# A change to a kernel

A Trainium2 kernel in Tile for eight cores. Each change is traced through the code before it is run; then its result is given, and at the end why.

## The inputs

From the reference program:

~~~python
D_MODEL = 1024
BATCH = 1
SEQ = 512
DEPTH = 1
D_MIX = D_MODEL
MLSTM_WIDTH = D_MIX // 2
MLSTM_HEADS = 4
MLSTM_HEAD_DIM = MLSTM_WIDTH // MLSTM_HEADS
MLSTM_CHUNK = 64
CONV_WIDTH = 4
POOL_WIDTH = D_MIX - MLSTM_WIDTH
POOL_WINDOWS = (2, 4, 8, 16)
POOL_GROUPS = len(POOL_WINDOWS)
POOL_GROUP_DIM = POOL_WIDTH // POOL_GROUPS
N_IN = 4 * MLSTM_WIDTH + 2 * MLSTM_HEADS + POOL_WIDTH
N_EXPERTS = 32
TOP_K = 4
D_FF = D_MODEL
SWIGLU_LIMIT = 7.0
SWIGLU_ALPHA = 1.702
EXPERT_BLOCK = 128
EPS = 1e-5
kernel_name = "hybrid_mlstm_pool_moe_block"
_drawn_inputs = setup_float32
def setup_float32(seed: int = 0) -> dict:
    key = jax.random.key(0)
    ks = jax.random.split(key, 20)
    f32 = jnp.float32
    L_, D, E, F, H = DEPTH, D_MODEL, N_EXPERTS, D_FF, MLSTM_HEADS
    nrm = lambda k, shape, s: jax.random.normal(k, shape, f32) * s
    x = jax.random.normal(ks[0], (BATCH, SEQ, D), f32)
    norm1_g = 1.0 + nrm(ks[1], (L_, D), 0.02)
    w_in = nrm(ks[2], (L_, D, N_IN), D ** -0.5)
    ig_b = nrm(ks[3], (L_, H), 0.1)
    fg_b = jnp.broadcast_to(jnp.linspace(3.0, 6.0, H, dtype=f32), (L_, H)) + nrm(ks[4], (L_, H), 0.1)
    conv_w = nrm(ks[5], (L_, CONV_WIDTH, 2 * MLSTM_WIDTH), CONV_WIDTH ** -0.5)
    head_norm_g = 1.0 + nrm(ks[6], (L_, MLSTM_WIDTH), 0.02)
    pool_w = nrm(ks[7], (L_, POOL_GROUPS, POOL_GROUP_DIM, POOL_GROUP_DIM), POOL_GROUP_DIM ** -0.5)
    pool_scale = 1.0 + nrm(ks[8], (L_, POOL_WIDTH), 0.02)
    w_out = nrm(ks[9], (L_, D_MIX, D), D_MIX ** -0.5)
    norm2_g = 1.0 + nrm(ks[10], (L_, D), 0.02)
    w_router = nrm(ks[11], (L_, D, E), D ** -0.5)
    b_router = nrm(ks[12], (L_, E), 0.01)
    w_gate = nrm(ks[13], (L_, E, D, F), D ** -0.5)
    b_gate = nrm(ks[14], (L_, E, F), 0.01)
    w_up = nrm(ks[15], (L_, E, D, F), D ** -0.5)
    b_up = nrm(ks[16], (L_, E, F), 0.01)
    w_down = nrm(ks[17], (L_, E, F, D), F ** -0.5)
    b_down = nrm(ks[18], (L_, E, D), 0.01)
    normf_g = 1.0 + nrm(ks[19], (D,), 0.02)
    return {"x": x, "norm1_g": norm1_g, "w_in": w_in, "ig_b": ig_b, "fg_b": fg_b,
            "conv_w": conv_w, "head_norm_g": head_norm_g, "pool_w": pool_w,
            "pool_scale": pool_scale, "w_out": w_out, "norm2_g": norm2_g,
            "w_router": w_router, "b_router": b_router, "w_gate": w_gate,
            "b_gate": b_gate, "w_up": w_up, "b_up": b_up, "w_down": w_down,
            "b_down": b_down, "normf_g": normf_g}
def setup_float32(seed=0):
    import zlib
    import numpy as np
    out = dict(_drawn_inputs(seed))
    spreads = {}
    factors = {'ig_b': 64.0,
     'head_norm_g': 2.67,
     'b_router': 2.748,
     'b_gate': 25.351,
     'b_up': 26.509,
     'b_down': 24.212,
     'normf_g': 22.781,
     'pool_scale': 2.836}
    for name, (base, spread) in spreads.items():
        noise = np.random.default_rng([zlib.crc32(name.encode()), seed]).standard_normal(out[name].shape)
        drawn = base * np.exp(spread * noise) if base else spread * noise
        out[name] = __import__('jax').numpy.asarray(drawn.astype(out[name].dtype))
    for name, factor in factors.items():
        out[name] = (out[name] * factor).astype(out[name].dtype)
    return out
def setup_inputs():
    return {k: jnp.asarray(v).astype(jnp.bfloat16) for k, v in setup_float32(0).items()}
~~~

## The kernel

This version passes the check below. Parts that the changes do not touch are left out, as marked.

~~~python
import numpy as np
import ml_dtypes
from concourse import bass, mybir
from concourse import replica_groups as groups
F32 = mybir.dt.float32
BF = mybir.dt.bfloat16
ALU = mybir.AluOpType
ACT = mybir.ActivationFunctionType
GROUP = [list(range(8))]
EPS = 1e-5
CAP = 128
WINDOWS = (2, 4, 8, 16)
def input_shard_spec():
    e8 = ("core_a", "core_b", "hbm")
    h4 = ("core_a", "core_b")
    return {
        "ig_b": (None, h4), "fg_b": (None, h4), "head_norm_g": (None, h4),
        "pool_w": (None, h4, None, None), "pool_scale": (None, h4),
        "w_gate": (None, e8, None, None), "b_gate": (None, e8, None),
        "w_up": (None, e8, None, None), "b_up": (None, e8, None),
        "w_down": (None, e8, None, None),
    }
def _tables():
    i = np.arange(128)
    ident = np.eye(128, dtype=np.float32)
    upper = (i[:, None] <= i[None, :]).astype(np.float32)
    pair = ((i[:, None] % 64) == (i[None, :] % 64)).astype(np.float32)
# ... lines 28 to 48 left out
def kernel(tc, ins, outs):
    nc = tc.nc
    ve, sc, pe, gp, sp = nc.vector, nc.scalar, nc.tensor, nc.gpsimd, nc.sync
# ... lines 52 to 58 left out
    pid = sp.partition_id()
# ... lines 60 to 65 left out
    with ExitStack() as top:
        cp = top.enter_context(tc.sbuf_pool(name="const", bufs=1))
        wp = top.enter_context(tc.sbuf_pool(name="wexp", bufs=8))
        pp = top.enter_context(tc.psum_pool(name="ps", bufs=8))
        def bank(name):
            return pp.tile([128, 512], F32, name=name, tag="ps")
        def bank16(name):
            return pp.tile([128, 1024], BF, name=name, tag="ps")
        c32 = cp.tile([128, 640], F32, name="c32")
        c16 = cp.tile([128, 640], BF, name="c16")
        ones16 = cp.tile([128, 128], BF, name="ones16")
        ident, upper, pair, ones32, maskneg = (c32[:, k * 128:(k + 1) * 128] for k in range(5))
        ident16, upper16, pair16, ustrict, iota = (c16[:, k * 128:(k + 1) * 128] for k in range(5))
        vecs = cp.tile([128, 96], F32, name="vecs")
# ... lines 80 to 83 left out
        core = cp.tile([128, 2], F32, name="core")
        igb = cp.tile([128, 1], BF, name="igb")
        fgb = cp.tile([128, 1], BF, name="fgb")
        mhalf = cp.tile([128, 4], F32, name="mhalf")
        x2b = cp.tile([128, 512], F32, name="x2b")
        gfrow = cp.tile([128, 512], BF, name="gfrow")
        gall = cp.tile([128, 8, 32], BF, name="gall")
        h2all = cp.tile([128, 8, 512], BF, name="h2all")
        junkw = cp.tile([128, 512], BF, name="junkw")
# ... lines 93 to 96 left out
        dummy = cp.tile([1, 1], F32, name="dummy")
# ... lines 98 to 101 left out
        xh = wp.tile([128, 8, 1024], BF, name="xh", tag="w")
        x_sb = xh[:, 0:4, :]
        hT = xh[:, 4:8, :].rearrange("p a (b t) -> p (a b) t", b=2)
        stage = mp.tile([18, 128], BF, name="stage")
        stage2 = mp.tile([64, 128], BF, name="stage2")
        gst = mp.tile([8, 128], BF, name="gst")
        sp.dma_start(out=c16[:, 0:128], in_=b16d[:, 0:128])
        sp.dma_start(out=x_sb[:, 0, :], in_=x[0:128, :])
        sp.dma_start(out=gst[:], in_=ins["norm1_g"][0].rearrange("(k p) -> k p", p=128))
# ... lines 111 to 113 left out
        w_vu = mp.tile([128, 8, 258], BF, name="w_vu")
        w_q = mp.tile([128, 8, 128], BF, name="w_q")
        w_k = mp.tile([128, 8, 128], BF, name="w_k")
        w_o = mp.tile([128, 8, 128], BF, name="w_o")
        wg8 = mp.tile([128, 8, 8], BF, name="wg8")
        w_inr = w_in.rearrange("(k p) c -> p k c", p=128)
        sp.dma_start(out=wg8[:], in_=w_inr[:, :, 2048:2056])
        sp.dma_start(out=w_vu[:, :, 0:128], in_=w_inr[:, :, bass.ds(h * 128 + 1024, 128)])
        sp.dma_start(out=w_vu[:, :, 128:256], in_=w_inr[:, :, bass.ds(h * 128 + 2056, 128)])
        sp.dma_start(out=c16[:, 128:640], in_=b16d[:, 128:640])
        sp.dma_start(out=w_k[:], in_=w_inr[:, :, bass.ds(h * 128 + 512, 128)])
        sp.dma_start(out=w_q[:], in_=w_inr[:, :, bass.ds(h * 128, 128)])
        sp.dma_start(out=igb[:], in_=ins["ig_b"][:, :].to_broadcast([128, 1]))
        sp.dma_start(out=fgb[:], in_=ins["fg_b"][:, :].to_broadcast([128, 1]))
        sp.dma_start(out=stage[8:12, :], in_=ins["conv_w"][0][:, bass.ds(h * 128, 128)])
        sp.dma_start(out=stage[12:16, :], in_=ins["conv_w"][0][:, bass.ds(h * 128 + 512, 128)])
        sp.dma_start(out=stage[16:17, :], in_=ins["head_norm_g"][:, :])
        sp.dma_start(out=stage[17:18, :], in_=ins["pool_scale"][:, :])
        sp.dma_start(out=w_o[:], in_=w_inr[:, :, bass.ds(h * 128 + 1536, 128)])
        sp.dma_start(out=core[:], in_=cored[bass.ds(pid, 1), :, :].rearrange("o p c -> (o p) c"))
        bpool = mp.tile([128, 512], BF, name="bpool")
        sp.dma_start(out=bpool[:], in_=poold[bass.ds(h, 1), :, :].rearrange("o p c -> (o p) c"))
        poolw = mp.tile([128, 128], BF, name="poolw")
        sp.dma_start(out=poolw[:], in_=ins["pool_w"][0, 0])
        w_out = wp.tile([128, 8, 1024], BF, name="w_out", tag="w")
# ... lines 139 to 143 left out
        x_mine = mp.tile([128, 512], BF, name="x_mine")
        g2row = mp.tile([128, 512], BF, name="g2row")
        wr16 = mp.tile([128, 8, 32], BF, name="wr16")
        brow = mp.tile([128, 32], BF, name="brow")
        bdn = mp.tile([32, 1024], BF, name="bdn")
        def later(d):
            tc.add_manual_dep(d.ins, norm_done.ins.name, mybir.DependencyInfo(
                mybir.DependencyClass.Sync, mybir.DependencyReason.DATA), reason="norm scale first")
        def small_loads():
            for hf in range(2):
                cols = slice(hf * 512, hf * 512 + 512)
                rows = slice(hf * 64, hf * 64 + 64)
                later(gp.dma_start(out=x_mine[rows, :], in_=x[bass.ds(pid_g64, 64), cols]))
                later(gp.dma_start(out=g2row[rows, :], in_=ins["norm2_g"][0:1, cols].to_broadcast([64, 512])))
                later(gp.dma_start(out=gfrow[rows, :], in_=ins["normf_g"][cols].unsqueeze(0).to_broadcast([64, 512])))
            later(gp.dma_start(out=wr16[:], in_=ins["w_router"][0].rearrange("(k p) e -> p k e", p=128)))
            later(gp.dma_start(out=brow[:], in_=ins["b_router"][:, :].to_broadcast([128, 32])))
            later(gp.dma_start(out=stage2[0:32, :], in_=ins["b_gate"][0].rearrange("e (k p) -> (e k) p", p=128)))
            later(gp.dma_start(out=stage2[32:64, :], in_=ins["b_up"][0].rearrange("e (k p) -> (e k) p", p=128)))
            later(gp.dma_start(out=bdn[:], in_=ins["b_down"][0]))
        W = {}
        stream = []
        def stream_load(dst, src, ahead=4):
            d = sp.dma_start(out=dst, in_=src)
            if len(stream) >= ahead:
                tc.add_manual_dep(d.ins, stream[-ahead].ins.name, mybir.DependencyInfo(
                    mybir.DependencyClass.Sync, mybir.DependencyReason.DATA), reason="few loads in flight")
            stream.append(d)
        for e in range(4):
            for step, nm in enumerate(("w_gate", "w_up", "w_down")):
                t = wp.tile([128, 8, 1024], BF, name=f"{nm}{e}", tag="w")
# ... lines 175 to 183 left out
                else:
                    for q in range(2):
                        for k in range(0, 8, 4):
                            for f in range(2):
                                cs = slice(f * 512 + q * 256, f * 512 + q * 256 + 256)
                                stream_load(t[:, k:k + 4, cs], src[:, k:k + 4, cs])
        pe_order = ExitStack()
        pe_order.enter_context(tc.manual_schedule(engines={mybir.EngineType.PE}))
        gp.tensor_copy(c32[:, 0:384], c16[:, 0:384])
        gp.tensor_scalar(maskneg, upper16, -1.0, 1e30, ALU.add, ALU.mult)
        def warm(n):
            wps = bank("warm")
            for _ in range(n):
                pe.matmul(wps[:], junkw[:, 0:128], junkw[:], start=True, stop=True)
        ss = mp.tile([128, 4], F32, name="ss")
        rs = mp.tile([128, 4], F32, name="rs")
        for tt in range(4):
            tps = bank16("tps")
            for k in range(8):
                pe.transpose(tps[:, k * 128:(k + 1) * 128], x_sb[:, tt, k * 128:(k + 1) * 128], ident16)
            if tt == 0:
                vps = bank16("vps")
                pe.transpose(vps[:, 0:8], gst[:], ident16[0:8, 0:8])
                ve.tensor_copy(vecs[:, 0:8], vps[:, 0:8])
            ve.tensor_tensor(hT[:, :, tt * 128:(tt + 1) * 128], tps[:].rearrange("p (k t) -> p k t", k=8),
                             g1.unsqueeze(2).to_broadcast([128, 8, 128]), ALU.mult)
            junk = mp2.tile([128, 1024], BF, name="junk", tag="th")
            sc.activation(junk[:], x_sb[:, tt, :], ACT.Square, accum_out=ss[:, tt:tt + 1])
            gp.tensor_scalar(ss[:, tt:tt + 1], ss[:, tt:tt + 1], 1.0 / 1024, EPS, ALU.mult, ALU.add)
            norm_done = gp.tensor_tensor(rs[:, tt:tt + 1], ss[:, tt:tt + 1], mhalf[:, 0:1], ALU.pow)
        warm(6)
        ve.tensor_copy(w_vu[:, :, 256:257], wg8[:, :, bass.ds(h_v, 1)])
        ve.tensor_copy(w_vu[:, :, 257:258], wg8[:, :, bass.ds(h_v + 4, 1)])
        vu = mp.tile([128, 4, 260], BF, name="vu")
        gz = mp.tile([128, 2, 4], F32, name="gz")
# ... lines 219 to 230 left out
        rb = mp.tile([128, 512], F32, name="rb")
        vps1 = bank16("vps1")
        pe.transpose(vps1[:, 0:18], stage[:], ident16[0:18, 0:18])
        ve.tensor_copy(vecs[:, 8:18], vps1[:, 8:18])
        def proj(w, name):
            ps = bank(name)
            for k in range(8):
                pe.matmul(ps[:], w[:, k, :], hT[:, k, :], start=k == 0, stop=k == 7)
            return ps
        diag = mp.tile([128, 2, 4, 128], BF, name="diag")
        for n, tap in ((1, ck), (0, cq)):
            for j in range(4):
                ve.tensor_scalar(diag[:, n, j, :], ident16, tap[:, j:j + 1], None, ALU.mult)
        pres = {}
        for n, w in ((1, w_k), (0, w_q)):
            pres[n] = mp.tile([128, 515], BF, name=f"pre{n}")
            gp.memset(pres[n][:, 0:3], 0.0)
        zi = mp.tile([128, 4], F32, name="zi")
        nf = mp.tile([128, 4], F32, name="nf")
        nfb = mp.tile([128, 1], F32, name="nfb")
        gp.tensor_scalar(nfb[:], fgb[:], -1.0, None, ALU.mult)
        sc.activation(nf[:], gz[:, 1, :], ACT.Softplus, bias=nfb[:], scale=-1.0)
        ve.tensor_scalar(zi[:], gz[:, 0, :], igb[:], None, ALU.add)
        sc.copy(rb[:], rbp[:])
        for tt in range(4):
            sc.activation(vu[:, tt, :].rearrange("p (a c) -> p a c", a=2)[:, :, 0:128],
                          vups[tt][:, 0:256].rearrange("p (a c) -> p a c", a=2), ACT.Copy, scale=rs[:, tt:tt + 1])
        small_loads()
        kps = proj(w_k, "kps")
# ... lines 260 to 262 left out
        bps = bank("bps")
        pe.matmul(bps[:, 0:4], upper, nf[:], start=True, stop=False)
        for t0 in range(3):
            pe.matmul(bps[:, t0 + 1:4], ones32, nf[:, t0:t0 + 1].to_broadcast([128, 3 - t0]), start=False, stop=t0 == 2)
        b_sb = mp.tile([128, 4], F32, name="b_sb")
        a_sb = mp.tile([128, 4], F32, name="a_sb")
        ve.tensor_tensor(a_sb[:], zi[:], bps[:, 0:4], ALU.add)
        ve.tensor_copy(b_sb[:], bps[:, 0:4])
        aps = bank("aps")
        pe.transpose(aps[0:4, 0:128], a_sb[:], ident)
        mrow = mp.tile([4, 128], F32, name="mrow")
        negrow = mp.tile([4, 128], F32, name="negrow")
        gp.memset(negrow[:], -1e30)
        ve.tensor_tensor_scan(mrow[:], aps[0:4, 0:128], negrow[:], -1e30, ALU.max, ALU.max)
        def conv(n, s_name):
            cps = bank("cps")
            for j in range(4):
                pe.matmul(cps[:], diag[:, n, j, :], pres[n][:, j:j + 512], start=j == 0, stop=j == 3)
            th = mp2.tile([128, 512], F32, name="th")
            sc.activation(th[:], cps[:], ACT.Tanh, scale=0.5)
            s = mp.tile([128, 512], BF, name=s_name)
            ve.scalar_tensor_tensor(s[:], th[:], 1.0, cps[:], ALU.add, ALU.mult)
            return s
        ks = conv(1, "ks")
# ... lines 287 to 291 left out
        carry = mp.tile([128, 4], F32, name="carry")
# ... lines 293 to 295 left out
        mb = mp.tile([128, 512], F32, name="mb")
        for tt in range(4):
            ve.tensor_scalar(mb[:, tt * 128:(tt + 1) * 128], mbp[:, tt * 128:(tt + 1) * 128], carry[:, tt:tt + 1], None, ALU.max)
        emm = mp.tile([128, 4], F32, name="emm")
        leps = mp.tile([128, 1], F32, name="leps")
        gp.memset(leps[:], float(np.log(EPS)))
        ve.tensor_tensor(emm[:], mcol[:, 0:4], carry[:], ALU.max)
        ve.tensor_tensor(emm[:], emm[:], b_sb[:], ALU.subtract)
        qs = conv(0, "qs")
        sc.activation(emm[:], emm[:], ACT.Exp, bias=leps[:], scale=-2.0)
        ops = proj(w_o, "ops")
        kscale = 0.25 * 128 ** -0.5
        sb = []
        for st in range(4):
            n = 512 - 128 * st
            em = mp2.tile([128, 512], F32, name="em")
            dm = mp2.tile([128, 128], F32, name="dm")
            ve.tensor_tensor(dm[:], maskneg, mb[:, st * 128:(st + 1) * 128], ALU.subtract)
            sc.activation(em[:, 0:128], dm[:], ACT.Exp, bias=a_sb[:, st:st + 1])
            if n > 128:
                sc.activation(em[:, 128:n], mb[:, (st + 1) * 128:512], ACT.Exp, bias=a_sb[:, st:st + 1], scale=-1.0)
            sps = bank("sps")
            pe.matmul(sps[:, 0:n], ks[:, st * 128:(st + 1) * 128], qs[:, st * 128:512], start=True, stop=True)
            s = mp.tile([128, n], BF, name=f"sb{st}")
            ve.scalar_tensor_tensor(s[:], sps[:, 0:n], kscale, em[:, 0:n], ALU.mult, ALU.mult)
            sb.append(s)
        og = mp.tile([128, 512], F32, name="og")
        ve.tensor_tensor(og[:], ops[:], rb[:], ALU.mult)
        sc.activation(og[:], og[:], ACT.Tanh, scale=0.5)
        hg = mp.tile([128, 1], F32, name="hg")
        ve.tensor_scalar(hg[:], hng, core[:, 1:2], 0.5, ALU.mult, ALU.mult)
        gp.tensor_scalar(og[:], og[:], 1.0, hg[:], ALU.add, ALU.mult)
        plp = bank("plp")
        for tt in range(4):
            sl = plp[:, tt * 128:(tt + 1) * 128]
            if tt == 0:
                pe.matmul(sl, vu[:, 0, 130:258], bpool[:, 256:384], start=True, stop=False)
                pe.matmul(sl, vu[:, 0, 130:258], bpool[:, 384:512], start=False, stop=True)
            else:
                pe.matmul(sl, vu[:, tt, 130:258], bpool[:, 0:128], start=True, stop=False)
                pe.matmul(sl, vu[:, tt - 1, 130:258], bpool[:, 128:256], start=False, stop=True)
        pooled = mp.tile([128, 512], BF, name="pooled")
        sc.copy(pooled[:], plp[:])
        psj = mp.tile([128, 1], F32, name="psj")
        ve.tensor_scalar(psj[:], psc, core[:, 0:1], None, ALU.mult)
        ypj = mp.tile([128, 512], F32, name="ypj")
        mxp = bank("mxp")
        pe.matmul(mxp[:], poolw[:], pooled[:], start=True, stop=True)
        sc.activation(ypj[:], mxp[:], ACT.Copy, scale=psj[:])
        stats = mp.tile([128, 4, 6], F32, name="stats")
        aggr = mp.tile([128, 4, 2], F32, name="aggr")
        dd = mp.tile([128, 4], F32, name="dd")
        tvar = mp.tile([128, 4], F32, name="tvar")
        nums = []
        for pr in range(2):
# ... lines 351 to 356 left out
            nums.append(nps)
            c2 = slice(pr * 2, pr * 2 + 2)
            sc.activation(dd[:, c2], nps[:].rearrange("p (i c) -> p i c", i=2)[:, :, 128], ACT.Square, scale=EPS ** 0.5)
            for i in range(2):
                tt = pr * 2 + i
# ... lines 362 to 365 left out
            for i in range(2):
                tt = pr * 2 + i
                ve.scalar_tensor_tensor(tvar[:, tt:tt + 1], dd[:, tt:tt + 1], emm[:, tt:tt + 1], aggr[:, tt, 1:2],
                                        ALU.max, ALU.add)
            gp.tensor_tensor(tvar[:, c2], tvar[:, c2], mhalf[:, 0:2], ALU.pow)
        nb = mp.tile([128, 4], F32, name="nb")
        ysrc = cp.tile([128, 8, 64], BF, name="ysrc")
        ytmp = mp2.tile([128, 512], F32, name="ytmp", tag="th")
        yps = bank16("yps")
        ysf = ysrc[:].rearrange("p s t -> p (s t)")
        for pr in range(2):
            c2 = slice(pr * 2, pr * 2 + 2)
            ve.scalar_tensor_tensor(nb[:, pr * 2 + 1:pr * 2 + 2], aggr[:, pr * 2 + 1, 0:1], -1.0,
                                    tvar[:, pr * 2 + 1:pr * 2 + 2], ALU.mult, ALU.mult)
            for i in range(2):
                tt = pr * 2 + i
                yn = mp2.tile([128, 128], BF, name="yn", bufs=4)
# ... lines 383 to 385 left out
                else:
                    sc.activation(yn[:], src, ACT.Identity, bias=nb[:, tt:tt + 1], scale=tvar[:, tt:tt + 1])
                pe.transpose(yps[:, tt * 128:(tt + 1) * 128], yn[:], ident16)
            hs = slice(pr * 256, pr * 256 + 256)
            ve.tensor_tensor(ytmp[:, hs], yps[:, hs], og[:, hs], ALU.mult)
            ve.tensor_tensor(ysf[:, hs], ytmp[:, hs], ypj[:, hs], ALU.add)
        yT = cp.tile([128, 8, 64], BF, name="yT")
        with tc.collective(replica_groups=GROUP, shared_outs=[yT[:]], sems=1) as cc:
            inc = cc.remote_dma_broadcast_einops(yT[:], ysrc[:], remote_sem=cc.sems[0], rearrange="R p S f -> S p R f")
            cc.wait_inc(cc.sems[0], inc, acquire=[yT[:]])
        xps = bank("xps")
        pe.matmul(xps[:], ident16, x_mine[:], start=True, stop=False)
        vps2 = bank16("vps2")
        pe.transpose(vps2[:, 0:64], stage2[:], ident16[0:64, 0:64])
        ve.tensor_copy(vecs[:, 26:90], vps2[:, 0:64])
        warm(8)
        for r in range(8):
            for hf in range(2):
                pe.matmul(xps[hf * 64:hf * 64 + 64, :], yT[:, r, :], w_out[:, r, hf * 512:hf * 512 + 512],
                          start=False, stop=r == 7)
        junk2 = mp2.tile([128, 512], BF, name="junk2", tag="th")
        ss2 = mp.tile([128, 2], F32, name="ss2")
        xg = mp.tile([128, 512], F32, name="xg")
        xhi = mp.tile([128, 512], BF, name="xhi")
        xlo = mp.tile([128, 512], BF, name="xlo")
        ve.tensor_tensor(xhi[:], xps[:], g2row[:], ALU.mult)
        sc.activation(junk2[:], xps[:], ACT.Square, accum_out=ss2[:, 0:1])
        ve.tensor_tensor(xg[:], xps[:], g2row[:], ALU.mult)
        ve.tensor_tensor(xlo[:], xg[:], xhi[:], ALU.subtract)
        pps = bank("pps")
        pe.matmul(pps[:, 0:1], pair, ss2[:, 0:1], start=True, stop=True)
        ve.tensor_scalar(ss2[:, 1:2], pps[:, 0:1], 1.0 / 1024, EPS, ALU.mult, ALU.add)
        r2 = mp.tile([128, 1], F32, name="r2")
        gp.tensor_tensor(r2[:], ss2[:, 1:2], mhalf[:, 0:1], ALU.pow)
        hsrc = cp.tile([128, 512], BF, name="hsrc")
        xT2 = mp.tile([128, 4, 2, 2, 64], BF, name="xT2")
        warm(3)
        for n, src in enumerate((xhi, xlo)):
            tp = bank16("tx")
            for c in range(4):
                pe.transpose(tp[:, c * 128:(c + 1) * 128], src[:, c * 128:(c + 1) * 128], ident16)
            i_ = tp[:, 0:512].rearrange("p (c f t) -> p c f t", c=4, f=2)
            if n == 0:
                ve.tensor_copy(xT2[:, :, :, 0, :], i_)
            else:
                sc.copy(xT2[:, :, :, 1, :], i_)
        sc.activation(hsrc[:], xg[:], ACT.Copy, scale=r2[:])
        pls = bank("pls")
        for k in range(8):
            pe.matmul(pls[:, 0:32], xT2[:, k % 4, k // 4].rearrange("p n t -> p (n t)"), wr16[:, k, :],
                      start=k == 0, stop=k == 7)
        pl = mp.tile([128, 32], F32, name="pl")
        ve.tensor_copy(pl[:], pls[:, 0:32])
        x2 = mp.tile([128, 512], F32, name="x2")
        sc.copy(x2[:], xps[:])
        lps = bank("lps")
        pe.matmul(lps[:, 0:32], pair, pl[:], start=True, stop=True)
        lg = mp.tile([128, 32], F32, name="lg")
        ve.scalar_tensor_tensor(lg[:], lps[:, 0:32], r2[:], brow[:], ALU.mult, ALU.add)
        mx = mp.tile([128, 8], F32, name="mx")
        ve.max(mx[:], lg[:])
        nm = mp.tile([128, 1], F32, name="nm")
        ve.tensor_scalar(nm[:], mx[:, 0:1], -1.0, None, ALU.mult)
        ex = mp.tile([128, 32], F32, name="ex")
        sc.activation(ex[:], lg[:], ACT.Exp, bias=nm[:])
        ge = mp.tile([128, 32], F32, name="ge")
        gs = mp.tile([128, 1], F32, name="gs")
        ve.scalar_tensor_tensor(ge[:], lg[:], mx[:, 3:4], ex[:], ALU.is_ge, ALU.mult, accum_out=gs[:])
        ve.reciprocal(gs[:], gs[:])
        gsrc = cp.tile([128, 32], BF, name="gsrc")
        ve.tensor_scalar(gsrc[:], ge[:], gs[:], None, ALU.mult)
        with tc.collective(replica_groups=GROUP, shared_outs=[gall[:], h2all[:]], sems=2) as cc:
            inc2 = cc.remote_dma_broadcast_einops(h2all[:], hsrc[:], remote_sem=cc.sems[1], repeat="R p f -> S p R f")
            inc = cc.remote_dma_broadcast_einops(gall[:], gsrc[:], remote_sem=cc.sems[0], repeat="R p f -> S p R f")
            cc.wait_inc(cc.sems[0], inc, acquire=[gall[:]])
            cc.wait_inc(cc.sems[1], inc2, acquire=[h2all[:]])
        warm(6)
        gtp = bank16("gtp")
        pe.transpose(gtp[0:32, 0:64], gsrc[0:64, :], ident16[0:64, 0:64])
        gT = mp.tile([32, 64], BF, name="gT")
        ve.tensor_copy(gT[:], gtp[0:32, 0:64])
        dps = bank("dps")
        for hf in range(2):
            pe.matmul(dps[hf * 64:hf * 64 + 64, :], gT[:], bdn[:, hf * 512:hf * 512 + 512], start=True, stop=True)
        ve.tensor_tensor(x2b[:], x2[:], dps[:], ALU.add)
        warm(6)
        mix.close()
        ep = top.enter_context(tc.sbuf_pool(name="moe", bufs=1, reuse_waits="tile"))
        ep2 = top.enter_context(tc.sbuf_pool(name="moe2", bufs=2, reuse_waits="tile"))
        hhs = [ep.tile([128, 8, 128], BF, name=f"hh{i}") for i in range(2)]
        gbuf = ep.tile([128, 8, 128], BF, name="gbuf")
        ubuf = ep.tile([128, 8, 128], BF, name="ubuf")
        tbuf = ep.tile([128, 8, 128], BF, name="tbuf")
        yT = [ep.tile([128, 8, 128], BF, name=f"yt{i}") for i in range(2)]
        for t in (*hhs, gbuf, ubuf, tbuf, *yT):
            gp.memset(t[:], 0.0)
        gm = ep.tile([128, 8, 4], BF, name="gm")
        mk = ep.tile([128, 8, 4], BF, name="mk")
        qp = ep.tile([128, 8, 4], BF, name="qp")
        ve.tensor_scalar(mk[:], gall[:, :, bass.ds(pid_v4, 4)], 0.0, None, ALU.is_gt)
        qps = bank("qps")
        pe.matmul(qps[:, 0:32], ustrict[0:64, :], mk[0:64].rearrange("p r e -> p (r e)"), start=True, stop=False)
        for r in range(7):
            pe.matmul(qps[:, (r + 1) * 4:32], ones16[0:64, :],
                      mk[0:64, r, :].unsqueeze(1).to_broadcast([64, 7 - r, 4]), start=False, stop=r == 6)
        cps_ = bank("cnt")
        for r in range(8):
            pe.matmul(cps_[0:1, 0:4], ones16[0:64, 0:1], mk[0:64, r, :], start=r == 0, stop=r == 7)
        qraw = ep.tile([128, 32], F32, name="qraw")
        sc.copy(qraw[:], qps[:, 0:32])
        cnt = ep.tile([1, 4], mybir.dt.int32, name="cnt")
        ve.tensor_scalar(cnt[:], cps_[0:1, 0:4], 16.0, 128.0, ALU.max, ALU.min)
        ve.scalar_tensor_tensor(qp[:].rearrange("p r e -> p (r e)"), qps[:, 0:32], 1.0,
                                mk[:].rearrange("p r e -> p (r e)"), ALU.add, ALU.mult)
        warm(5)
        ve.tensor_copy(gm[:], gall[:, :, bass.ds(pid_v4, 4)])
        def load_width(eng, kind, e):
            n = nc.values_load(cnt[0:1, e:e + 1], engines=[kind], min_val=16, max_val=128,
                               skip_runtime_bounds_check_because="clamped to 16..128 when it is written")
            row = eng.shape_register(2 * e)
            eng.move_shape([row], [[(1, n)]])
            if eng is pe:
                return row, None
            blk = eng.shape_register(2 * e + 1)
            eng.move_shape([blk], [[(1, n), (128, 4)]])
            return row, blk
        ET = mybir.EngineType
        yes, pts, Ps, xTs, wid = {}, {}, {}, {}, {}
        rsrc = ep.tile([128, 8, 512], BF, name="rsrc")
        rdst = ep.tile([128, 8, 512], BF, name="rdst")
        rsf = rsrc[:].rearrange("p r f -> p (r f)")
        hsrcs = [rsf[:, q * 2048:q * 2048 + 2048].rearrange("p (r f) -> p r f", r=8) for q in range(2)]
        hdt = wp.tile([128, 2, 8, 256], BF, name="hdt", tag="w")
        hdsts = [hdt[:, q] for q in range(2)]
        def combine(es, owners):
            for s in owners:
                cps = bank("comb")
                for n, e in enumerate(es):
                    for hf in range(2):
                        pe.matmul(cps[hf * 64:hf * 64 + 64, :], pts[e][:, s * 64:(s + 1) * 64],
                                  yes[e][:, hf * 512:hf * 512 + 512], start=n == 0, stop=n == len(es) - 1)
                if s % 2 == 0:
                    ve.tensor_copy(rsrc[:, s, :], cps[:])
                else:
                    sc.copy(rsrc[:, s, :], cps[:])
        def gather(e):
            P = ep2.tile([128, 8, 128], BF, name="P")
            ve.tensor_tensor(P[:], iota.unsqueeze(1).to_broadcast([128, 8, 128]),
                             qp[:, :, e:e + 1].to_broadcast([128, 8, 128]), ALU.is_equal)
            wa = load_width(sc, ET.Activation, e)
            wv = load_width(ve, ET.DVE, e)
            pa, pb = bank("pa"), bank("pb")
            for c in range(4):
                cs = slice(c * 128, c * 128 + 128)
                for r in range(8):
                    pe.matmul(pa[:, cs], h2all[0:64, r, cs], P[0:64, r, :], start=r == 0, stop=r == 7)
                    pe.matmul(pb[:, cs], h2all[64:128, r, cs], P[64:128, r, :], start=r == 0, stop=r == 7)
            wid[e] = (load_width(pe, ET.PE, e)[0], wa, wv)
            xT = ep2.tile([128, 8, 128], BF, name="xT")
            ve.tensor_copy(xT[:, 0:4, :].shape_from_register(wv[1]),
                           pa[:].rearrange("p (k c) -> p k c", k=4).shape_from_register(wv[1]))
            sc.activation(xT[:, 4:8, :].shape_from_register(wa[1]),
                          pb[:].rearrange("p (k c) -> p k c", k=4).shape_from_register(wa[1]), ACT.Copy)
            Ps[e], xTs[e] = P, xT
        def wide(ps, wname, e, rhs):
            w = wid[e][0]
            for f in range(4):
                F = ps[1] * 4 + f
                for k in range(8):
                    pe.matmul(ps[0][:, f * 128:(f + 1) * 128].shape_from_register(w),
                              W[wname, e][:, k, F * 128:(F + 1) * 128],
                              rhs[:, k, :].shape_from_register(w), start=k == 0, stop=k == 7)
        def ffn_gate(e):
            xT = xTs[e]
            w, wa, wv = wid[e]
            for b in range(2):
                blk = slice(b * 4, b * 4 + 4)
                gps = bank("gps")
                wide((gps, b), "w_gate", e, xT)
                for f in range(4):
                    F = b * 4 + f
# ... lines 567 to 570 left out
                sc.activation(tbuf[:, blk, :].shape_from_register(wa[1]), gbuf[:, blk, :].shape_from_register(wa[1]),
                              ACT.Tanh, scale=0.851)
                ve.scalar_tensor_tensor(gbuf[:, blk, :], tbuf[:, blk, :], 1.0, gbuf[:, blk, :], ALU.add, ALU.mult)
        def ffn_up(e):
            xT, hh = xTs[e], hhs[e % 2]
            w, wa, wv = wid[e]
            for b in range(2):
                blk = slice(b * 4, b * 4 + 4)
                ups = bank("ups")
                wide((ups, b), "w_up", e, xT)
                for f in range(4):
                    F = b * 4 + f
# ... lines 583 to 585 left out
                ve.tensor_scalar(ubuf[:, blk, :], ubuf[:, blk, :], 7.0, -7.0, ALU.min, ALU.max)
                ve.scalar_tensor_tensor(hh[:, blk, :], ubuf[:, blk, :], 1.0, gbuf[:, blk, :], ALU.add, ALU.mult)
        def scatter_setup(e):
            P = Ps[e]
            gcp = bank("gcp")
            for r in range(8):
                pe.matmul(gcp[:, 0:1], P[0:64, r, :], gm[0:64, r, e:e + 1], start=r == 0, stop=r == 7)
            gc = ep2.tile([128, 1], F32, name="gc")
            ve.tensor_scalar(gc[:], gcp[:, 0:1], 0.5, None, ALU.mult)
            ptp = bank16("ptp")
            for r in range(8):
                pe.transpose(ptp[:, r * 64:(r + 1) * 64], P[0:64, r, :], ident16[0:64, 0:64])
            pt = ep.tile([128, 512], BF, name=f"pt{e}")
            sc.copy(pt[:], ptp[:, 0:512])
            pts[e] = pt
            return gc
        def down(e, gc):
            w, wa, wv = wid[e]
            t = yT[e % 2]
            for b in range(2):
                yps = bank("yps")
                wide((yps, b), "w_down", e, hhs[e % 2])
                src = yps[:].rearrange("p (k c) -> p k c", k=4)
                if b == 0:
                    ve.tensor_copy(t[:, 0:4, :].shape_from_register(wv[1]), src.shape_from_register(wv[1]))
                else:
                    sc.activation(t[:, 4:8, :].shape_from_register(wa[1]), src.shape_from_register(wa[1]), ACT.Copy)
            return t
        def rows(e, t, gc):
            y = ep.tile([128, 1024], BF, name=f"y{e}")
            tp = bank16("ytp")
            for F in range(8):
                pe.transpose(tp[:, F * 128:(F + 1) * 128], t[:, F, :], ident16)
            ve.tensor_scalar(y[:, 0:512], tp[:, 0:512], gc[:], None, ALU.mult)
            sc.activation(y[:, 512:1024], tp[:, 512:1024], ACT.Copy, scale=gc[:])
            yes[e] = y
        def down_half(e, q):
            w, wa, wv = wid[e]
            yps = bank("yq")
# ... lines 625 to 633 left out
            else:
                sc.activation(t.shape_from_register(wa[1]), src.shape_from_register(wa[1]), ACT.Copy)
        def rows_half(e, gc, q):
            yq = ep.tile([128, 2, 256], BF, name=f"yq{q}")
            tp = bank16("ytq")
            for i in range(4):
                pe.transpose(tp[:, i * 128:(i + 1) * 128], yT[e % 2][:, q * 4 + i, :], ident16)
            ve.tensor_scalar(yq[:, 0, :], tp[:, 0:256], gc[:], None, ALU.mult)
            sc.activation(yq[:, 1, :], tp[:, 256:512], ACT.Copy, scale=gc[:])
            return yq
        def combine_half(e, yq, q):
            for s2 in range(4):
                cps = bank("combh")
                for i in range(2):
                    s = s2 * 2 + i
                    for hf in range(2):
                        pe.matmul(cps[hf * 64:hf * 64 + 64, i * 256:i * 256 + 256], pts[e][:, s * 64:(s + 1) * 64],
                                  yq[:, hf, :], start=True, stop=True)
                dst = hsrcs[q][:, s2 * 2:s2 * 2 + 2, :].rearrange("p s f -> p (s f)")
                if s2 % 2 == 0:
                    ve.tensor_copy(dst, cps[:])
                else:
                    sc.copy(dst, cps[:])
        def overflow():
            n = nc.values_load(most[0:1, 0:1], min_val=0, max_val=512,
                               skip_runtime_bounds_check_because="a count of 512 tokens")
            with tc.If(n > CAP, preferred_fallthrough_block=False):
                qn = ep.tile([128, 8, 4], F32, name="qn")
                qnf = qn[:].rearrange("p r e -> p (r e)")
                ve.scalar_tensor_tensor(qnf, qraw[:], 1.0, mk[:].rearrange("p r e -> p (r e)"), ALU.add, ALU.mult)
                P, xT, hh, pt, y, gc = Ps[3], xTs[3], hhs[0], pts[0], yes[0], gcs
                wt = [wp.tile([128, 8, 1024], BF, name=f"wo{i}", tag="w") for i in range(3)]
                ov = wp.tile([128, 2, 8, 512], BF, name="ov", tag="w")
                osum, odst = ov[:, 0], ov[:, 1]
                gp.memset(osum, 0.0)
                with tc.For_i(1, (n + (CAP - 1)) // CAP, 1):
                    ve.tensor_scalar(qnf, qnf, float(-CAP), None, ALU.add)
                    for e in range(4):
                        for t, nm in zip(wt, ("w_gate", "w_up", "w_down")):
# ... lines 673 to 680 left out
                        for r in range(8):
                            pe.transpose(ptp[:, r * 64:(r + 1) * 64], P[0:64, r, :], ident16[0:64, 0:64])
                        sc.copy(pt[:], ptp[:, 0:512])
                        for half in range(2):
                            pa = bank("opa")
                            rw = slice(half * 64, half * 64 + 64)
                            for c in range(4):
                                cs = slice(c * 128, c * 128 + 128)
                                for r in range(8):
                                    pe.matmul(pa[:, cs], h2all[rw, r, cs], P[rw, r, :], start=r == 0, stop=r == 7)
                            ve.tensor_copy(xT[:, half * 4:half * 4 + 4, :], pa[:].rearrange("p (k c) -> p k c", k=4))
                        for b in range(2):
                            blk = slice(b * 4, b * 4 + 4)
                            for w, t, bias in ((wt[0], gbuf, bg_all), (wt[1], ubuf, bu_all)):
                                ps = bank("ogu")
                                for f in range(4):
                                    F = b * 4 + f
# ... lines 698 to 700 left out
                                for f in range(4):
                                    F = b * 4 + f
                                    sc.activation(t[:, F, :], ps[:, f * 128:(f + 1) * 128], ACT.Identity,
                                                  bias=bias[:, e * 8 + F:e * 8 + F + 1])
                            ve.tensor_scalar(gbuf[:, blk, :], gbuf[:, blk, :], 7.0, None, ALU.min)
                            sc.activation(tbuf[:, blk, :], gbuf[:, blk, :], ACT.Tanh, scale=0.851)
                            ve.scalar_tensor_tensor(gbuf[:, blk, :], tbuf[:, blk, :], 1.0, gbuf[:, blk, :],
                                                    ALU.add, ALU.mult)
                            ve.tensor_scalar(ubuf[:, blk, :], ubuf[:, blk, :], 7.0, -7.0, ALU.min, ALU.max)
                            ve.scalar_tensor_tensor(hh[:, blk, :], ubuf[:, blk, :], 1.0, gbuf[:, blk, :],
                                                    ALU.add, ALU.mult)
                        for b in range(2):
                            ps = bank("oy")
                            for k in range(8):
                                pe.matmul(ps[:], hh[:, k, :], wt[2][:, k, b * 512:b * 512 + 512],
                                          start=k == 0, stop=k == 7)
                            ve.tensor_scalar(y[:, b * 512:b * 512 + 512], ps[:], gc[:], None, ALU.mult)
                        for s in range(8):
                            ps = bank("oc")
                            for hf in range(2):
                                pe.matmul(ps[hf * 64:hf * 64 + 64, :], pt[:, s * 64:(s + 1) * 64],
                                          y[:, hf * 512:hf * 512 + 512], start=True, stop=True)
                            ve.tensor_tensor(osum[:, s, :], osum[:, s, :], ps[:], ALU.add)
                with tc.collective(replica_groups=GROUP, shared_outs=[odst], sems=1) as cc:
                    inc = cc.remote_dma_broadcast_einops(odst, osum, remote_sem=cc.sems[0],
                                                         rearrange="R p S f -> S p R f")
                    cc.wait_inc(cc.sems[0], inc, acquire=[odst])
                for r in range(8):
                    ve.tensor_tensor(fin[:], fin[:], odst[:, r, :], ALU.add)
                for q in range(2):
                    cs = slice(q * 256, q * 256 + 256)
                    sc.activation(junk3[:, cs], fin[:, cs], ACT.Square, accum_out=ss3[:, q:q + 1])
                ve.tensor_tensor(fg[:], fin[:], gfrow[:], ALU.mult)
                finish(osum, osrc[:], to_all, gp, gp)
        gcs = ep.tile([128, 1], F32, name="gcs")
        gather(0)
        mall = ep.tile([128, 8, 32], BF, name="mall")
        most = ep.tile([1, 2], mybir.dt.int32, name="most")
        ve.tensor_scalar(mall[:], gall[:], 0.0, None, ALU.is_gt)
        mps = bank("most")
        for r in range(8):
            pe.matmul(mps[0:1, 0:32], ones16[0:64, 0:1], mall[0:64, r, :], start=r == 0, stop=r == 7)
        ve.reduce_max(most[:, 0:1], mps[0:1, 0:32], axis=mybir.AxisListType.X)
        pend = None
        for e in range(3):
            ffn_gate(e)
            ffn_up(e)
            if pend is not None:
                rows(*pend)
            gc = scatter_setup(e)
            gather(e + 1)
            pend = (e, down(e, gc), gc)
        gc = scatter_setup(3)
        rows(*pend)
        with tc.collective(replica_groups=GROUP, shared_outs=[rdst[:], *hdsts], sems=3) as cc:
            incs = []
            def send(dst, src):
                sem = cc.sems[len(incs)]
                incs.append((sem, cc.remote_dma_broadcast_einops(dst, src, remote_sem=sem,
                                                                 rearrange="R p S f -> S p R f"), dst))
            combine((0, 1, 2), range(4))
            ffn_gate(3)
            ffn_up(3)
            combine((0, 1, 2), range(4, 8))
            send(rdst[:], rsrc[:])
            for q in range(2):
                down_half(3, q)
            yqs = [rows_half(3, gc, q) for q in range(2)]
            for q in range(2):
                combine_half(3, yqs[q], q)
                send(hdsts[q], hsrcs[q])
            for sem, inc, dst in incs:
                cc.wait_inc(sem, inc, acquire=[dst])
        fpss = [bank("fpsa"), bank("fpsb")]
        for q in range(2):
            for r in range(8):
                pe.matmul(fpss[q][:, 0:256], ident16, rdst[:, r, q * 256:q * 256 + 256], start=r == 0, stop=False)
        fin = ep.tile([128, 512], F32, name="fin")
        fg = ep.tile([128, 512], F32, name="fg")
        junk3 = ep.tile([128, 512], BF, name="junk3")
        ss3 = ep.tile([128, 4], F32, name="ss3")
        for q in range(2):
            cs = slice(q * 256, q * 256 + 256)
            for r in range(8):
                pe.matmul(fpss[q][:, 0:256], ident16, hdsts[q][:, r, :], start=False, stop=r == 7)
            ve.tensor_tensor(fin[:, cs], fpss[q][:, 0:256], x2b[:, cs], ALU.add)
            sc.activation(junk3[:, cs], fin[:, cs], ACT.Square, accum_out=ss3[:, q:q + 1])
            ve.tensor_tensor(fg[:, cs], fin[:, cs], gfrow[:, cs], ALU.mult)
        def to_all(dst):
            with tc.collective(replica_groups=GROUP, shared_outs=[dst], sems=1) as cc:
                inc = cc.remote_dma_broadcast_einops(dst, osrc[:], remote_sem=cc.sems[0], repeat="R p f -> S p R f")
                cc.wait_inc(cc.sems[0], inc, acquire=[dst])
        def to_first(dst):
            with tc.collective(replica_groups=GROUP, shared_outs=[dst], sems=1) as cc:
                for arm in tc.SwitchCoreId([mybir.EngineType.Pool], n=128):
                    chip = arm.logical - arm.logical % 8
                    phys = [groups.logical_to_physical_core_id(chip + r, arm.pa.node_id) for r in range(8)]
                    masks = [groups.get_dma_mask_from_physical(phys[r], phys[0]) for r in range(8)]
                    me = arm.logical % 8
                    if me:
                        to = groups.PhysicalAddress.from_phys(phys[0], node_id=arm.pa.node_id)
                        cc.remote_dma(dst[:, me, :], dst[:, 0, :], remote_sem=cc.sems[0], pid=to.pnc,
                                      routing_id=to.rid, dma_engine_mask=masks[me])
                    else:
                        cc.wait_entry_barrier(synchronizes=[])
                        cc.wait_inc(cc.sems[0], sum(bin(m).count("1") for m in masks[1:]), acquire=[dst])
        def finish(dst, osrc, gather, q0, q1):
            pps2 = bank("pps2")
            for q in range(2):
                pe.matmul(pps2[:, 0:1], pair, ss3[:, q:q + 1], start=q == 0, stop=q == 1)
            ve.tensor_scalar(ss3[:, 2:3], pps2[:, 0:1], 1.0 / 1024, EPS, ALU.mult, ALU.add)
            gp.tensor_tensor(r3[:], ss3[:, 2:3], mhalf[:, 0:1], ALU.pow)
            ve.tensor_scalar(osrc[:, 0:256], fg[:, 0:256], r3[:], None, ALU.mult)
            sc.activation(osrc[:, 256:512], fg[:, 256:512], ACT.Copy, scale=r3[:])
            gather(dst)
            q0.dma_start(out=outv[0], in_=dst[0:64])
            q1.dma_start(out=outv[1], in_=dst[64:128])
        r3 = ep.tile([128, 1], F32, name="r3")
        osrc = ep.tile([128, 512], BF, name="osrc")
        outv = out.rearrange("(r t) (f d) -> f t r d", t=64, f=2)
        finish(rdst[:], rdst[:, 0, :], to_first, sp, sc)
        overflow()
        pe_order.close()
~~~

## The check

Each version is built for the chip and then run in the instruction-level simulator with its race detector on. The run must end, and the outputs must be finite and agree with the reference within bounds. A version can fail by a data race, a semaphore race, a deadlock, NaN or inf, wrong values, a read of memory that it has not written, or a refusal by the build. The simulator fills memory that was never written with NaN and refuses most reads of bytes that still belong to an earlier tile. Tile gives a tile its slot at its first write; tiles of one tag take their slots in the order in which the code first writes them, while other ready work may be reordered; a deadlock over slots is found when the kernel is built.

## Change 1, to the kernel above

~~~diff
--- before.py
+++ after.py
@@ -752,7 +752,8 @@
             pend = (e, down(e, gc), gc)
         gc = scatter_setup(3)
         rows(*pend)
-        with tc.collective(replica_groups=GROUP, shared_outs=[rdst[:], *hdsts], sems=3) as cc:
+        ofin = wp.tile([128, 8, 512], BF, name="ofin", tag="w")
+        with tc.collective(replica_groups=GROUP, shared_outs=[rdst[:], *hdsts, ofin[:]], sems=4) as cc:
             incs = []
             def send(dst, src):
                 sem = cc.sems[len(incs)]
@@ -771,27 +772,8 @@
                 send(hdsts[q], hsrcs[q])
             for sem, inc, dst in incs:
                 cc.wait_inc(sem, inc, acquire=[dst])
-        fpss = [bank("fpsa"), bank("fpsb")]
-        for q in range(2):
-            for r in range(8):
-                pe.matmul(fpss[q][:, 0:256], ident16, rdst[:, r, q * 256:q * 256 + 256], start=r == 0, stop=False)
-        fin = ep.tile([128, 512], F32, name="fin")
-        fg = ep.tile([128, 512], F32, name="fg")
-        junk3 = ep.tile([128, 512], BF, name="junk3")
-        ss3 = ep.tile([128, 4], F32, name="ss3")
-        for q in range(2):
-            cs = slice(q * 256, q * 256 + 256)
-            for r in range(8):
-                pe.matmul(fpss[q][:, 0:256], ident16, hdsts[q][:, r, :], start=False, stop=r == 7)
-            ve.tensor_tensor(fin[:, cs], fpss[q][:, 0:256], x2b[:, cs], ALU.add)
-            sc.activation(junk3[:, cs], fin[:, cs], ACT.Square, accum_out=ss3[:, q:q + 1])
-            ve.tensor_tensor(fg[:, cs], fin[:, cs], gfrow[:, cs], ALU.mult)
-        def to_all(dst):
-            with tc.collective(replica_groups=GROUP, shared_outs=[dst], sems=1) as cc:
-                inc = cc.remote_dma_broadcast_einops(dst, osrc[:], remote_sem=cc.sems[0], repeat="R p f -> S p R f")
-                cc.wait_inc(cc.sems[0], inc, acquire=[dst])
-        def to_first(dst):
-            with tc.collective(replica_groups=GROUP, shared_outs=[dst], sems=1) as cc:
+            def to_first(dst):
+                sem = cc.sems[3]
                 for arm in tc.SwitchCoreId([mybir.EngineType.Pool], n=128):
                     chip = arm.logical - arm.logical % 8
                     phys = [groups.logical_to_physical_core_id(chip + r, arm.pa.node_id) for r in range(8)]
@@ -799,25 +781,43 @@
                     me = arm.logical % 8
                     if me:
                         to = groups.PhysicalAddress.from_phys(phys[0], node_id=arm.pa.node_id)
-                        cc.remote_dma(dst[:, me, :], dst[:, 0, :], remote_sem=cc.sems[0], pid=to.pnc,
+                        cc.remote_dma(dst[:, me, :], dst[:, 0, :], remote_sem=sem, pid=to.pnc,
                                       routing_id=to.rid, dma_engine_mask=masks[me])
                     else:
-                        cc.wait_entry_barrier(synchronizes=[])
-                        cc.wait_inc(cc.sems[0], sum(bin(m).count("1") for m in masks[1:]), acquire=[dst])
-        def finish(dst, osrc, gather, q0, q1):
-            pps2 = bank("pps2")
+                        cc.wait_inc(sem, sum(bin(m).count("1") for m in masks[1:]), acquire=[dst])
+            fpss = [bank("fpsa"), bank("fpsb")]
             for q in range(2):
-                pe.matmul(pps2[:, 0:1], pair, ss3[:, q:q + 1], start=q == 0, stop=q == 1)
-            ve.tensor_scalar(ss3[:, 2:3], pps2[:, 0:1], 1.0 / 1024, EPS, ALU.mult, ALU.add)
-            gp.tensor_tensor(r3[:], ss3[:, 2:3], mhalf[:, 0:1], ALU.pow)
-            ve.tensor_scalar(osrc[:, 0:256], fg[:, 0:256], r3[:], None, ALU.mult)
-            sc.activation(osrc[:, 256:512], fg[:, 256:512], ACT.Copy, scale=r3[:])
-            gather(dst)
-            q0.dma_start(out=outv[0], in_=dst[0:64])
-            q1.dma_start(out=outv[1], in_=dst[64:128])
-        r3 = ep.tile([128, 1], F32, name="r3")
+                for r in range(8):
+                    pe.matmul(fpss[q][:, 0:256], ident16, rdst[:, r, q * 256:q * 256 + 256], start=r == 0, stop=False)
+            fin = ep.tile([128, 512], F32, name="fin")
+            fg = ep.tile([128, 512], F32, name="fg")
+            junk3 = ep.tile([128, 512], BF, name="junk3")
+            ss3 = ep.tile([128, 4], F32, name="ss3")
+            for q in range(2):
+                cs = slice(q * 256, q * 256 + 256)
+                for r in range(8):
+                    pe.matmul(fpss[q][:, 0:256], ident16, hdsts[q][:, r, :], start=False, stop=r == 7)
+                ve.tensor_tensor(fin[:, cs], fpss[q][:, 0:256], x2b[:, cs], ALU.add)
+                sc.activation(junk3[:, cs], fin[:, cs], ACT.Square, accum_out=ss3[:, q:q + 1])
+                ve.tensor_tensor(fg[:, cs], fin[:, cs], gfrow[:, cs], ALU.mult)
+            r3 = ep.tile([128, 1], F32, name="r3")
+            outv = out.rearrange("(r t) (f d) -> f t r d", t=64, f=2)
+            def finish(dst, osrc, gather, q0, q1):
+                pps2 = bank("pps2")
+                for q in range(2):
+                    pe.matmul(pps2[:, 0:1], pair, ss3[:, q:q + 1], start=q == 0, stop=q == 1)
+                ve.tensor_scalar(ss3[:, 2:3], pps2[:, 0:1], 1.0 / 1024, EPS, ALU.mult, ALU.add)
+                gp.tensor_tensor(r3[:], ss3[:, 2:3], mhalf[:, 0:1], ALU.pow)
+                ve.tensor_scalar(osrc[:, 0:256], fg[:, 0:256], r3[:], None, ALU.mult)
+                sc.activation(osrc[:, 256:512], fg[:, 256:512], ACT.Copy, scale=r3[:])
+                gather(dst)
+                q0.dma_start(out=outv[0], in_=dst[0:64])
+                q1.dma_start(out=outv[1], in_=dst[64:128])
+            finish(ofin[:], ofin[:, 0, :], to_first, sp, sc)
         osrc = ep.tile([128, 512], BF, name="osrc")
-        outv = out.rearrange("(r t) (f d) -> f t r d", t=64, f=2)
-        finish(rdst[:], rdst[:, 0, :], to_first, sp, sc)
+        def to_all(dst):
+            with tc.collective(replica_groups=GROUP, shared_outs=[dst], sems=1) as cc:
+                inc = cc.remote_dma_broadcast_einops(dst, osrc[:], remote_sem=cc.sems[0], repeat="R p f -> S p R f")
+                cc.wait_inc(cc.sems[0], inc, acquire=[dst])
         overflow()
         pe_order.close()
~~~

### Trace

**Step 1. The diff, hunk by hunk.**
- Hunk 1 adds `ofin`, [128, 8, 512] BF, tag "w" of pool `wp` (bufs=8). The three-output collective becomes `shared_outs=[rdst[:], *hdsts, ofin[:]], sems=4`.
- Hunk 2 moves `to_first` into that collective on `cc.sems[3]`. It moves the `fpss`, `fin`, `fg`, `junk3` and `ss3` work from after the collective to inside it.
- Hunk 3 drops `cc.wait_entry_barrier(synchronizes=[])`. `r3`, `outv` and `finish` move inside, and the call becomes `finish(ofin[:], ofin[:, 0, :], to_first, sp, sc)`, where it used `rdst`. `to_all` moves below, unaltered.

**Step 2. Does `ofin` get a slot without a cycle?**
The first-write order of tag "w" is xh (0), w_out (1), then gate, up and down for experts 0 to 3 (2 to 13), hdt (14), ofin (15), wo0 to wo2 (16 to 18), ov (19). With eight slots, number 15 follows number 7, `w_down1`. The last reader of that tile is `down(1, gc)`, issued in trip e = 1, before the collective opens. hdt follows number 6, `w_up1`, which is read earlier still. In overflow, wo0 to wo2 follow `w_gate2`, `w_up2`, `w_down2`, and ov follows `w_gate3`; these are all read before `overflow()`. No cycle appears.
The slot is 8·1024·2 = 16384 bytes and `ofin` needs 8·512·2 = 8192, so the pool does not grow.

**Step 3. Do names resolve?**
`finish` reads `ss3`, `fg`, `r3` and `outv`, all assigned before its call. Inside it `osrc` is a parameter, so the later tile `osrc` is not needed by the first call. `overflow()` runs after `osrc` and `to_all` exist. `to_first` binds its own `sem`, so the loop `for sem, inc, dst in incs` does not disturb it. Its free name `cc` is the open collective at the call, because `to_all` and `overflow` bind their own. The names hold.

**Step 4. Semaphore indices.**
`send` uses `cc.sems[len(incs)]`: `rdst` takes 0, `hdsts[0]` takes 1, `hdsts[1]` takes 2. `to_first` takes 3. No two streams share a semaphore, which matches the Trainium skill's DMA page, where two transfers in flight on one semaphore can satisfy a wait early. On core 0 the awaited value is the sum of mask bits for cores 1 to 7, the same sum as before the change. Nothing else increments core 0's `sems[3]`.

**Step 5. Does the removed entry barrier leave a hole?**
Formerly core 0 sent nothing in its private collective, so it waited for entry explicitly. In the merged one, every core, core 0 included, issues three broadcasts before reaching `to_first`. Core 0 computes `fpss` only after `cc.wait_inc` on all three, so every peer has already sent into it. A peer's send to core 0's `ofin` comes after that peer received core 0's own broadcasts, which core 0 issues inside the collective, after entry. `ofin` on core 0 is therefore past its entry by then. No lost order is visible on the printed lines.

**Step 6. PSUM and the sums.**
`fpsa` and `fpsb` are separate banks. For q = 0, r = 0 over `rdst` has start=True and the r = 7 matmul over `hdsts[0]` has stop=True; q = 1 is the same in its own bank. Each group's flags are unaltered. `rdst` and `hdsts` are acquired by the waits above the reads. `pps2` runs two matmuls, q = 0 starting and q = 1 stopping. The arithmetic is as before.

**Step 7. Local writes of `ofin[:, 0, :]`.**
`finish` writes `osrc[:, 0:256]` on VectorE and `osrc[:, 256:512]` on ScalarE, thus `ofin[:, 0, 0:256]` and `ofin[:, 0, 256:512]`: all of index 0, BF in SBUF, legal for both engines. Peer writes land at `dst[:, me, :]` with me = 1 to 7, disjoint from index 0. Core 0 therefore holds index 0 from itself and 1 to 7 from its peers, with `acquire=[dst]` before its output DMAs. Core 0's data is complete.

**Step 8. Who writes `ofin` on cores 1 to 7?**
The arm `if me:` only sends: `cc.remote_dma(dst[:, me, :], dst[:, 0, :], ...)`. The destination is core 0's memory (`to` is built from `phys[0]`); the source is the local index 0. Take core 3: locally `ofin[:, 0, :]` is written by step 7. No core sends to core 3, because every target is `phys[0]`. Nothing writes `ofin[:, 1:8, :]` on core 3. The same holds for cores 1 and 7.

Yet the lines after `gather(dst)` sit outside the switch and run on every core:
`q0.dma_start(out=outv[0], in_=dst[0:64])`
`q1.dma_start(out=outv[1], in_=dst[64:128])`
Each reads all eight indices r, so 7·512·2 = 7168 bytes per partition on cores 1 to 7 have no writer under the name `ofin`.

**Step 9. Was this covered before?**
Formerly `dst` was `rdst[:]`. Every core's `rdst` was filled at r = 0 to 7 by the eight cores' broadcast `send(rdst[:], rsrc[:])` and acquired with `cc.wait_inc`. The non-zero cores then stored a stale but written buffer. The move to a fresh tile removes that writer. The bytes underneath are those of an earlier weight tile in the reused slot, `w_down1` by step 2's count.

**Step 10. Could something else initialise them?**
Listing `ofin[:]` in `shared_outs` names it as a destination, but it moves no data. There is no memset of `ofin`. The `wait_inc` with `acquire=[dst]` runs only in the `else` arm, on core 0. `overflow` comes later and its `finish` uses `osum`. No printed line supplies the bytes. If the declaration transfers ownership without clearing, the old finite weights would be read on cores whose output may not matter; that leaves some room for a pass.

**Step 11. Weighing.**
Slots, names, semaphores, banks and the entry order close in steps 2 to 7. The remaining fault is met on every schedule: on cores 1 to 7 the output DMAs read seven eighths of `ofin` that no instruction or peer wrote. The forecast is a refused read of bytes never written for this tile, still holding another tile's data. The uncertainty is whether a shared output counts as taken over at the collective's entry.

Verdict before the run: it reads memory that it has not written, or goes out of bounds (chance of passing: 24 in 100).

### Result

The version read memory that it had not written, or went out of bounds.

~~~text
concourse.bass_interp.WorkerFailure: Worker process crashed during simulation: 2 (exit code 1), 3 (exit code 1), 4 (exit code 1), 5 (exit code 1), 6 (exit code 1), 7 (exit code 1), 8 (exit code 1)
Worker 2 raised RuntimeError: Attempt to read data for sbuf tensor ofin_2065 (id: 160) accessed memory that's potentially conflicting with
- w_down1_231 (line 174, id: 42)
(The other workers' errors are in this exception's `raised`, and on stderr.)
~~~

## Trying a fix

Step 8 found it: workers 2 to 8 (cores 1 to 7) run finish's output DMAs over all of ofin_2065 (id 160), although only index 0 is written there; the rest still belongs to w_down1_231 (id 42, line 174). A local fill before the collective opens supplies it.

~~~diff
--- before.py
+++ after.py
@@ -754,4 +754,5 @@
         rows(*pend)
         ofin = wp.tile([128, 8, 512], BF, name="ofin", tag="w")
+        gp.memset(ofin[:], 0.0)
         with tc.collective(replica_groups=GROUP, shared_outs=[rdst[:], *hdsts, ofin[:]], sems=4) as cc:
             incs = []
~~~

The memset writes all eight indices on every core, and the collective's entry should follow it, so peers' writes to core 0 land later. It makes ofin number 14 of tag "w" and hdt number 15, behind w_up1 and w_down1, both last read before the collective: no cycle and no added space. The risk is a hidden fault in the merged collective, such as local writes to a shared output or the dropped entry wait; a pass is more likely. Chance of passing: 77 in 100.

The patched version passed the check.

The run confirms that a local fill gives every byte of `ofin` a writer. It was not run on a chip. The patch cures the read and keeps the merged collective. On the printed lines it changes no value that core 0 stores; on cores 1 to 7, indices 1 to 7 are stored as zeros instead of left-over weight bytes. Filling index 0 as well is more than the fault needs. The forecast's slot numbers rest partly on left-out lines, and the pass shows no cycle but not which slots were taken.

## Why change 1 failed

The rule comes from the simulator, which refuses most reads of bytes that still belong to an earlier tile, those of these output DMAs among them. In the passing kernel `dst` was `rdst[:]`, which the broadcasts had filled on every core.

Only the checker likely objects: a chip would read old weight bytes and store them on cores 1 to 7, where the passing kernel also stored non-results (not run).

The trace in hindsight. Step 8 decided it, and step 2 had named the exact tile, `w_down1`, which the message confirms.

Three steps have false parts. Step 10 says the wait_inc "runs only in the `else` arm, on core 0". By default it runs nothing; it declares a count, and the join pads the other arms to it. It still supplies no bytes. Step 5 makes the same mistake when it has core 0 compute `fpss` only after all three waits: each matmul waits only for the count of the buffer that it reads, though the finished sums do need all three, so its conclusion stands. Step 2 places `ov` after `wo0` to `wo2`, but `gp.memset(osum, 0.0)` writes `ov` before the loop that loads them, so `ov` follows `w_gate2` and `wo0` to `wo2` follow `w_up2`, `w_down2` and `w_gate3`; all of these are read before `overflow()`, so there is still no cycle.

The result settles the doubt of steps 10 and 11: for the simulator's read check, listing `ofin[:]` in `shared_outs` does not count as writing it. The patched version also leaves out the entry barrier and keeps the merged collective, so the check found no fault there. Step 2's order rests partly on left-out lines, such as the load of `w_out`; the message confirms it for `ofin` in the failing version.

To carry over. When a gather destination moves from an already filled buffer to a fresh tile, check on every core, not only the receiving one, that each byte that the core reads has a writer there under the new name. Reads in code outside a core switch are easy to miss, since every core runs them.
